# A change to a kernel

A Trainium2 kernel in raw Bass for eight cores. Each change is traced through the code before it is run; then its result is given, and at the end why.

## The inputs

From the reference program:

~~~python
D_MODEL = 1024
BATCH = 8
SEQ = 4096
DEPTH = 2
D_MIX = D_MODEL
D_A = D_MIX // 2
D_B = D_MIX - D_A
CHUNK = 128
H_A = 4
HD_A = D_A // H_A
H_B = 4
HD_B = D_B // H_B
CONV_W = 31
D_FF = 4 * D_MODEL
IN_COLS = 2 * D_A + 2 * D_B
EPS = 1e-6
def setup_inputs(seed: int = 0) -> dict:
    key = jax.random.key(seed)
    ks = jax.random.split(key, 20)
    f32 = jnp.float32
    nrm = lambda k, shape, scale: jax.random.normal(k, shape, f32) * scale
    return {
        "x": jax.random.normal(ks[0], (BATCH, SEQ, D_MODEL), f32),
        "norm1_g": 1.0 + nrm(ks[1], (DEPTH, D_MODEL), 0.05),
        "w_in": nrm(ks[2], (DEPTH, D_MODEL, IN_COLS), D_MODEL ** -0.5),
        "sgu_ln_g": 1.0 + nrm(ks[3], (DEPTH, D_A), 0.05),
        "sgu_ln_b": nrm(ks[4], (DEPTH, D_A), 0.02),
        "sgu_w": nrm(ks[5], (DEPTH, H_A, CHUNK, CHUNK), CHUNK ** -0.5),
        "sgu_b": 1.0 + nrm(ks[6], (DEPTH, H_A, CHUNK), 0.1),
        "conv_w": nrm(ks[7], (DEPTH, CONV_W, D_B), CONV_W ** -0.5),
        "conv_b": nrm(ks[8], (DEPTH, D_B), 0.02),
        "conv_ln_g": 1.0 + nrm(ks[9], (DEPTH, D_B), 0.05),
        "conv_ln_b": nrm(ks[10], (DEPTH, D_B), 0.02),
        "w_out": nrm(ks[11], (DEPTH, D_MIX, D_MODEL), D_MIX ** -0.5),
        "norm2_g": 1.0 + nrm(ks[12], (DEPTH, D_MODEL), 0.05),
        "w_ff1": nrm(ks[13], (DEPTH, D_MODEL, D_FF), D_MODEL ** -0.5),
        "w_ff2": nrm(ks[14], (DEPTH, D_FF, D_MODEL), D_FF ** -0.5),
        "final_g": 1.0 + nrm(ks[15], (D_MODEL,), 0.05),
    }
~~~

## The kernel

This version passes the check below. Parts that the changes do not touch are left out, as marked.

~~~python
import numpy as np
from contextlib import ExitStack
import concourse.bass as bass
import concourse.mybir as mybir
from concourse.bass_utils import run_bass_kernel_spmd
F32 = mybir.dt.float32
BF16 = mybir.dt.bfloat16
AF = mybir.ActivationFunctionType
ALU = mybir.AluOpType
AX = mybir.AxisListType
D = 1024
T = 4096
TB = 1024
# ... lines 14 to 18 left out
PH = 4
NM = TB // PH
NQ = (KW - 1 + PH - 1) // PH + 1
HALO = NQ - 1
NS = NQ * PH
O_G1, O_G2, O_GF, O_SLG, O_SLB, O_CB, O_CG, O_CBE = 0, 16, 32, 40, 48, 56, 88, 120
NPV = 152
T_WS, T_BIAS, T_TAP = 0, 1024, 2048
NPT = 2048 + 32 * NS
LI = 2
SLOTS = 8
FILLS = [("wi", 2), ("wi", 3), ("wi", 1), ("wi", 0)] + [("tap", g) for g in range(4)] + [("wo", 0), ("wo", 1)]
# ... lines 31 to 40 left out
def slot_of(i, *fill):
    return (i * NFILL + FILL_NO[fill]) % SLOTS
def done_with(i, fill):
    kind = fill[0]
    if kind == "wi":
        return {2: ("proj", i, 1, 3), 3: ("proj", i, 1, 3), 1: ("v", i, 7), 0: ("u", i, 3, 1)}[fill[1]]
    if kind == "tap":
        return ("conv", i, fill[1])
    if kind == "wo":
        return ("wout", i, 1, 4 * fill[1] + 3)
    if kind == "w1":
        return ("ff1", i, fill[1], 1, 4 * fill[2] + 3)
    return ("ff2", i, fill[1], 1, 4 * fill[2] + 3)
def slot_before(i, *fill):
    n = i * NFILL + FILL_NO[fill] - SLOTS
    return done_with(n // NFILL, FILLS[n % NFILL]) if n >= 0 else None
def following(na, nb):
    out = [[] for _ in range(na)]
    ia = ib = 0
    while ia < na or ib < nb:
        if ib >= nb or (ia < na and ia * nb <= ib * na):
# ... lines 62 to 66 left out
class Counts:
    def __init__(self, nc, stack, known):
        self.nc, self.stack, self.known = nc, stack, known
        self.handle, self.value, self.now = {}, {}, {}
    def sem(self, kind):
        if kind not in self.handle:
            self.handle[kind] = self.stack.enter_context(self.nc.semaphore("s_" + kind))
        return self.handle[kind]
    def tick(self, kind, *key, by=1):
        self.value[kind] = self.value.get(kind, 0) + by
        self.now[(kind,) + key] = self.value[kind]
        return self.sem(kind), by
    def dma(self, kind, *key):
        return self.tick(kind, *key, by=16)
# ... lines 81 to 83 left out
    def wait_ge(self, kind, *key):
        v = self.counts.known.get((kind,) + key)
        if v is None:
            assert not self.counts.known, (kind,) + key
            return
        if self.seen.get(kind, 0) < v:
            self.engine.wait_ge(self.counts.sem(kind), v)
            self.seen[kind] = v
def build_once(known):
    nc = bass.Bass("TRN2", target_bir_lowering=False)
    xT = nc.dram_tensor("xT", [D, T], F32, kind="ExternalInput").ap()
    w_in = nc.dram_tensor("w_in", [2 * D, 2048], F32, kind="ExternalInput").ap()
# ... lines 96 to 98 left out
    pv_d = nc.dram_tensor("pv", [128, NPV], F32, kind="ExternalInput").ap()
    pt_d = nc.dram_tensor("pt", [128, NPT], F32, kind="ExternalInput").ap()
# ... lines 101 to 106 left out
    C = Counts(nc, st, known)
# ... lines 108 to 110 left out
    H = sb("H", [128, 8, TB], BF16)
    MIX = sb("MIX", [128, 8, TB], BF16)
    U = sb("U", [128, 4, TB], BF16)
    VN = sb("VN", [128, 8, 512], BF16)
    Fb = sb("F", [128, 2, 8, 512], BF16)
    GP = sb("GP", [128, 4, PH, HALO + NM], BF16)
# ... lines 117 to 122 left out
    W = sb("W", [128, SLOTS, 8, 512], BF16)
    TP8 = sb("TP8", [128, 32, 128], BF16)
    NSF = sb("NSF", [128, 512], F32)
    PV = sb("PV", [128, NPV], F32)
    TAPS = sb("TAPS", [128, 32, NS], BF16)
    MASK = sb("MASK", [128, 32], BF16)
    WM = sb("WM", [128, 8, 128], BF16)
    ADD = sb("ADD", [128, 8, 128], F32)
    ONESB = sb("ONESB", [128, 128], BF16)
    SEL = sb("SEL", [128, 128], BF16)
    ONESJ = sb("ONESJ", [128, 128], BF16)
    NEGJ = sb("NEGJ", [128, 128], BF16)
    CBS = sb("CBS", [128, 8], F32)
# ... lines 136 to 143 left out
    def bank(b, n=1):
        return PSA[:, b * 512:(b + n) * 512]
# ... lines 146 to 150 left out
    PT = F_f32[:, 0:NPT]
    NJF = F_f32[:, NPT:NPT + 128]
# ... lines 153 to 156 left out
    def tsl(tt):
        return slice(tt * 512, (tt + 1) * 512)
# ... lines 159 to 162 left out
    def mixv(kc, tt):
        return MIX[:, kc, :].rearrange("p (j m) -> p j m", j=PH)[:, :, tt * 128:(tt + 1) * 128]
    def pvc(off, i):
        return PV[:, off + i: off + i + 1]
    def xs(dc, tt):
        return X[:, dc, tsl(tt)]
# ... lines 169 to 172 left out
    def tapflat(slot):
        return W[:, slot, :, :].rearrange("p a b -> p (a b)")
    def mean_ap(gi):
        return RT[:, gi // 2, (gi % 2) * NM:(gi % 2 + 1) * NM]
    relu_slots = [SIG[:, 0, :], SIG[:, 1, :], RT[:, 0, :], RT[:, 1, :]]
    NL = LI * NB
    def place(i):
        return i // LI, i % LI
    def is_last(i):
        return i % LI == LI - 1
    def has_more(i):
# ... lines 184 to 190 stand in the diff
    def expand(parts):
        return [(n, k) for n, c in parts for k in range(c)]
    def tensor_program():
        pe, on = nc.tensor, Waits(nc.tensor, C)
        emptied = {}
        turn = {"banks": [0, 1, 2, 3, 4, 5], "k": 0}
        def set_banks(banks):
# ... lines 198 to 202 left out
        def claim(b, *by):
            if b in emptied:
                on.wait_ge(*emptied[b])
            emptied[b] = by
        def weights_in(i, *fill):
            if i == 0 and fill[0] == "wi" and fill[1] >= 2:
                return
            if fill[0] == "tap":
                if i >= LI:
                    on.wait_ge("tapld%d" % fill[1], i)
                return
            on.wait_ge("w%d" % slot_of(i, *fill), i, fill)
        def norm_sum(i, n, tt, buf):
            b = 6 + tt
            claim(b, "ln", i, n, tt)
            for dc in range(8):
                on.wait_ge("sq", i, n, tt, dc)
                mm = pe.matmul(bank(b), lhsT=ONESB[:], rhs=sqbuf(buf, dc), start=(dc == 0), stop=(dc == 7))
            mm.then_inc(*C.tick("ss", i, n, tt))
        def gated(i, tt, gi):
            sv, sg = slot_of(i, "wi", 2), slot_of(i, "wi", 3)
            weights_in(i, "wi", 2)
# ... lines 225 to 245 stand in the diff
            b = V_BANK[tc]
            claim(b, "gv", i, tc)
            for dc in range(8):
                on.wait_ge("h", i, "n1", tc // 4, dc)
                mm = pe.matmul(bank(b), lhsT=H[:, dc, tc * 128:(tc + 1) * 128], rhs=W[:, s, dc, :],
                               start=(dc == 0), stop=(dc == 7))
            mm.then_inc(*C.tick("v", i, tc))
        def u_mm(i, cc, tt):
            s = slot_of(i, "wi", 0)
            weights_in(i, "wi", 0)
            b = U_BANK[cc][tt]
            claim(b, "ug", i, cc, tt)
            for dc in range(8):
                mm = pe.matmul(bank(b), lhsT=W[:, s, dc, cc * 128:(cc + 1) * 128], rhs=H[:, dc, tsl(tt)],
                               start=(dc == 0), stop=(dc == 7))
            mm.then_inc(*C.tick("u", i, cc, tt))
        def conv_mm(i, gi):
            l = i % LI
            tapf = tapflat(slot_of(i, "tap", gi))
# ... lines 265 to 268 left out
            for a in range(PH):
                b = b0 + a // 2
                if a % 2 == 0:
                    claim(b, "evac", i, gi)
                if i < LI:
                    on.wait_ge("taps", i, gi, a)
                    on.wait_ge("tap8", i, gi)
                o = bank(b)[:, (a % 2) * NM:(a % 2 + 1) * NM]
                for q in range(NQ):
                    lhs = tapf[:, (a * 8 + q) * 128:(a * 8 + q + 1) * 128] if q < 8 else TP8[:, (l * 4 + gi) * 4 + a, :]
                    mm = pe.matmul(o, lhsT=lhs, rhs=GP[:, gi, a, HALO - q:HALO - q + NM],
                                   start=(q == 0), stop=(q == NQ - 1))
            mm.then_inc(*C.tick("conv", i, gi))
        def conv_mean(i, gi):
            b = MEAN_BANK[gi]
            claim(b, "cmean", i, gi)
            on.wait_ge("csum", i, gi)
            pe.matmul(bank(b)[:, 0:NM], lhsT=NEGJ[:], rhs=CS[:, gi % 2, :], start=True,
                      stop=True).then_inc(*C.tick("mean", i, gi))
        def conv_var(i, pair):
            b = VAR_BANK[pair]
            claim(b, "cln", i, pair)
            for k in range(2):
                on.wait_ge("csq", i, 2 * pair + k)
                for a in range(PH):
                    mm = pe.matmul(bank(b)[:, k * NM:(k + 1) * NM], lhsT=ONESJ[:],
                                   rhs=SQ[:, k, a * NM:(a + 1) * NM], start=(a == 0), stop=(a == PH - 1))
            mm.then_inc(*C.tick("var", i, pair))
        def sgu_mm(i, h, cg):
            l = i % LI
            b = SGU_BANK[h][cg]
            claim(b, "sgu1", i, h, cg)
            for k in range(4):
                tc = cg * 4 + k
                on.wait_ge("vn", i, tc)
                mm = pe.matmul(bank(b)[:, k * 128:(k + 1) * 128], lhsT=VN[:, tc, h * 128:(h + 1) * 128],
                               rhs=WM[:, l * 4 + h, :], start=True, stop=True)
            mm.then_inc(*C.tick("sgu", i, h, cg))
        def wout_mm(i, tt, dco, b, kcs):
            s = slot_of(i, "wo", dco // 4)
            weights_in(i, "wo", dco // 4)
            for kc in kcs:
                if kc < 4:
                    on.wait_ge("sgu2", i, kc, tt)
                else:
                    on.wait_ge("gather%d" % (kc - 4), i)
                mm = pe.matmul(bank(b), lhsT=W[:, s, kc, (dco % 4) * 128:(dco % 4 + 1) * 128], rhs=mixv(kc, tt),
                               start=(kc == 0), stop=(kc == 7))
            if kcs[-1] == 7:
                mm.then_inc(*C.tick("wout", i, tt, dco))
                wout_bank[(i, tt, dco)] = b
        def wout_whole(i, tt, dco):
            b = next_bank()
            claim(b, "xo", i, tt, dco)
            wout_mm(i, tt, dco, b, range(8))
        def ff1_mm(i, q, tt, hc):
            s = slot_of(i, "w1", q, hc // 4)
            weights_in(i, "w1", q, hc // 4)
            b = next_bank()
            claim(b, "f", i, q, tt, hc)
            ff1_bank[(i, q, tt, hc)] = b
            for dc in range(8):
                on.wait_ge("h", i, "n2", tt, dc)
                mm = pe.matmul(bank(b), lhsT=W[:, s, dc, (hc % 4) * 128:(hc % 4 + 1) * 128], rhs=H[:, dc, tsl(tt)],
                               start=(dc == 0), stop=(dc == 7))
            mm.then_inc(*C.tick("ff1", i, q, tt, hc))
        def ff2_mm(i, q, tt, dco):
            s = slot_of(i, "w2", q, dco // 4)
            weights_in(i, "w2", q, dco // 4)
            b = next_bank()
            claim(b, "xf", i, q, tt, dco)
            ff2_bank[(i, q, tt, dco)] = b
            for hc in range(8):
                on.wait_ge("f", i, q, tt, hc)
                mm = pe.matmul(bank(b), lhsT=W[:, s, hc, (dco % 4) * 128:(dco % 4 + 1) * 128], rhs=Fb[:, tt, hc, :],
                               start=(hc == 0), stop=(hc == 7))
            mm.then_inc(*C.tick("ff2", i, q, tt, dco))
        on.wait_ge("sel")
        claim(0, "jones")
        pe.matmul(bank(0)[:, 0:128], lhsT=SEL[:], rhs=SEL[:], start=True, stop=True).then_inc(*C.tick("selmm"))
        on.wait_ge("ones")
        norm_sum(0, "n1", 0, "u")
        for i in range(NL):
            more, last = has_more(i), is_last(i)
# ... lines 353 to 359 stand in the diff
                        norm_sum(i, "n1", 1, "u")
                    if carry[k][0] == "fs":
                        norm_sum(i - 1, "nf", 1, "v")
            for gi in range(4):
                gated(i, 1, gi)
# ... lines 365 to 376 stand in the diff
            v_mm(i, 0)
            conv_mm(i, 0)
            v_mm(i, 1)
            conv_mean(i, 0)
            conv_mm(i, 1)
            v_mm(i, 2)
# ... lines 383 to 402 left out
            for dco in range(7):
# ... lines 404 to 406 left out
                claim(OUT_BANK[dco], "xo", i, 0, dco)
# ... lines 408 to 413 left out
            norm_sum(i, "n2", 0, "v")
            for dco in range(1, 8):
                wout_whole(i, 1, dco)
            for q in range(3):
                for hc in range(8):
                    ff1_mm(i, q, 0, hc)
                    if q == 0 and hc == 0:
                        norm_sum(i, "n2", 1, "u")
                for hc in range(8):
                    ff1_mm(i, q, 1, hc)
                pre = expand([("sq", 8), ("ss", 1)]) if more and q == 2 else []
                fol = following(16, len(pre))
                for k in range(16):
                    ff2_mm(i, q, k // 8, k % 8)
                    for j in fol[k]:
                        if pre[j][0] == "ss":
                            norm_sum(i + 1, "n1", 0, "u")
# ... lines 431 to 436 left out
            for hc in range(8):
                ff1_mm(i, 3, 1, hc)
                for j in fol[hc]:
                    if side[j][0] == "fs":
                        norm_sum(i, "nf", 0, "v")
                    elif side[j][0] == "ss0":
                        norm_sum(i + 1, "n1", 0, "u")
                    elif side[j][0] == "ss1":
                        norm_sum(i + 1, "n1", 1, "u")
            for dco in range(8):
                ff2_mm(i, 3, 1, dco)
        norm_sum(NL - 1, "nf", 1, "v")
    def side_of(i):
        if not is_last(i):
            return expand([("ss0", 1), ("h0", 8)])
        return expand([("fs", 1), ("fx", 10)] + ([("sq1", 8), ("ss1", 1)] if has_more(i) else []))
    def scalar_program():
        act, on = nc.scalar, Waits(nc.scalar, C)
        def square(i, n, tt, dc, src, buf):
# ... lines 456 to 468 stand in the diff
                        on.wait_ge("ss", i, "n2" if tt == 0 else "nf", 0)
# ... lines 470 to 479 stand in the diff
            on.wait_ge("ss", i, n, tt)
            if free is not None:
                on.wait_ge(*free)
            act.activation(out=ns, in_=bank(6 + tt), func=AF.Ln, bias=EPSC[:], scale=1.0 / D).then_inc(*C.tick("ln", i, n, tt))
            on.wait_ge("ln", i, n, tt)
            act.activation(out=ns, in_=ns, func=AF.Exp, scale=-0.5).then_inc(*C.tick("rstd", i, n, tt))
        def rstd1(i, tt):
            rstd(i, "n1", tt, NSD[:, tt, :], ("h", i - 1, "n2", tt, 7) if i else None)
# ... lines 488 to 492 left out
        def tanh(i, tt, gi):
            on.wait_ge("proj", i, tt, gi)
            if tt == 0 and gi < 2 and i > 0:
                on.wait_ge("f", i - 1, 3, 1, 7)
            elif tt or gi >= 2:
                on.wait_ge("glu", i, *((tt, gi - 2) if gi >= 2 else (0, gi + 2)))
            act.activation(out=SIG[:, gi % 2, :], in_=bank(proj_banks.get((i, tt, gi), (0, 0))[1]), func=AF.Sigmoid
                           ).then_inc(*C.tick("tanh", i, tt, gi))
        def v_gelu(i, tc):
            on.wait_ge("v", i, tc)
            if i == 0:
                on.wait_ge("add")
                on.wait_ge("wm")
                on.wait_ge("tapcast")
            elif tc == 0:
                on.wait_ge("ff2", i - 1, 3, 1, 7)
            act.activation(out=gv(tc), in_=bank(V_BANK[tc]), func=AF.Gelu).then_inc(*C.tick("gv", i, tc))
        def u_gelu(i, cc, tt):
            on.wait_ge("u", i, cc, tt)
            if cc == 0:
                on.wait_ge("ss", i, "n1", 1)
            act.activation(out=U[:, cc, tsl(tt)], in_=bank(U_BANK[cc][tt]),
                           func=AF.Gelu).then_inc(*C.tick("ug", i, cc, tt))
        def conv_mean(i, gi):
# ... lines 517 to 519 left out
            act.activation(out=mean_ap(gi), in_=bank(MEAN_BANK[gi])[:, 0:NM],
                           func=AF.Identity).then_inc(*C.tick("cmean", i, gi))
        def conv_sq(i, gi):
# ... lines 523 to 525 left out
            elif i > 0:
                on.wait_ge("sgu2", i - 1, 3, 1)
            act.activation(out=SQ[:, gi % 2, :], in_=cc_buf(gi), func=AF.Square).then_inc(*C.tick("csq", i, gi))
        def ln_conv(i, p):
# ... lines 530 to 532 left out
            act.activation(out=RT[:, p, :], in_=bank(VAR_BANK[p]), func=AF.Ln, bias=EPSC[:],
# ... lines 534 to 555 left out
        def relu(i, q, tt, hc):
# ... lines 557 to 559 left out
                p = k - 4
                on.wait_ge("f", i, p // 16, (p // 8) % 2, p % 8)
            elif k < 2:
                on.wait_ge("silu", i, 2)
            else:
                on.wait_ge("cnorm", i, 3)
            act.activation(out=relu_slots[k % 4], in_=bank(ff1_bank.get((i, q, tt, hc), 0)),
# ... lines 567 to 587 stand in the diff
            for gi in range(4):
                tanh(i, 1, gi)
            warm(AF.Gelu)
            v_gelu(i, 0)
            v_gelu(i, 1)
            conv_mean(i, 0)
            conv_sq(i, 0)
# ... lines 595 to 624 left out
            for dco in range(8):
                square(i, "n2", 0, dco, xs, "v")
            square(i, "n2", 1, 0, xs, "u")
            n2_rstd(i, 0)
            for dco in range(1, 8):
                square(i, "n2", 1, dco, xs, "u")
            for q in range(3):
# ... lines 632 to 637 left out
                if more and q == 2:
                    for dc in range(8):
                        square(i + 1, "n1", 0, dc, ms, "u")
                    rstd(i + 1, "n1", 0, NSD[:, 0, :], ("h", i, "n2", 0, 7))
            for hc in range(8):
                relu(i, 3, 0, hc)
            for dco in range(8):
                if last:
                    square(i, "nf", 0, dco, xs, "v")
                else:
                    square(i + 1, "n1", 0, dco, xs, "u")
            side = side_of(i)
            fol = following(8, len(side))
            for hc in range(8):
                relu(i, 3, 1, hc)
                for j in fol[hc]:
                    what, dc = side[j]
                    if what == "fs":
                        rstdf(i, 0)
                    elif what == "sq1":
                        square(i + 1, "n1", 1, dc, ms, "u")
                    elif what == "ss0":
                        rstd1(i + 1, 0)
                    elif what == "ss1":
                        rstd1(i + 1, 1)
            for dco in range(8):
                if last:
                    square(i, "nf", 1, dco, xs, "v")
                else:
                    square(i + 1, "n1", 1, dco, xs, "u")
        rstdf(NL - 1, 1)
    def vector_program():
        dve, on = nc.vector, Waits(nc.vector, C)
        def norm_h(i, n, tt, dc, src):
            l = i % LI
            on.wait_ge("pv", 0)
            on.wait_ge("rstd", i, n, tt)
            if n == "n2":
                on.wait_ge("u", i, 3, tt)
            elif i > 0:
                on.wait_ge("ff1", i - 1, 3, tt, 7)
            if src is ms:
                on.wait_ge("xm%d" % dc, i, tt)
            ho, ns, xa = H[:, dc, tsl(tt)], NSD[:, tt, :], src(dc, tt)
            dve.scalar_tensor_tensor(out=ho, in0=xa, scalar=pvc(O_G1 if n == "n1" else O_G2, l * 8 + dc), in1=ns,
                                     op0=ALU.mult, op1=ALU.mult).then_inc(*C.tick("h", i, n, tt, dc))
        def final_x(i, tt, dc):
# ... lines 685 to 687 left out
            dve.scalar_tensor_tensor(out=xs(dc, tt), in0=xs(dc, tt), scalar=pvc(O_GF, dc), in1=NSF[:], op0=ALU.mult,
# ... lines 689 to 692 left out
        def gate(i, tt, gi):
            on.wait_ge("tanh", i, tt, gi)
            if i and not is_last(i):
                on.wait_ge("h", i, "n1", 1, 7)
            if i and is_last(i):
                on.wait_ge("wout", i - 1, 1, 7)
            dve.tensor_tensor(out=phases(mixv(4 + gi, tt)), in0=chunks(SIG[:, gi % 2, :]),
                              in1=chunks(bank(proj_banks.get((i, tt, gi), (0, 0))[0])), op=ALU.mult).then_inc(*C.tick("glu", i, tt, gi))
        def taps(i, k):
            l, gi, a = i % LI, k // 5, k % 5 - 1
            if a < 0:
                lg = l * 16 + gi * 4
                on.wait_ge("mask")
                on.wait_ge("tapcast")
                dve.tensor_tensor(out=TP8[:, lg:lg + 4, :].rearrange("p g (c s) -> p g c s", c=32),
                                  in0=TAPS[:, lg:lg + 4, 32:36].unsqueeze(2).to_broadcast([128, 4, 32, 4]),
                                  in1=MASK[:].unsqueeze(1).unsqueeze(3).to_broadcast([128, 4, 32, 4]),
                                  op=ALU.mult).then_inc(*C.tick("tap8", i, gi))
                return
            before = slot_before(i, "tap", gi)
            if before is not None:
                on.wait_ge(*before)
                n = i * NFILL + FILL_NO[("tap", gi)] - SLOTS
                on.wait_ge("ws%d" % slot_of(i, "tap", gi), n)
            lg = l * 4 + gi
            out = tapflat(slot_of(i, "tap", gi))[:, a * 1024:(a + 1) * 1024].rearrange("p (q c s) -> p q c s", c=32, s=PH)
            dve.tensor_tensor(out=out, in0=TAPS[:, lg * 4 + a, 0:32].rearrange("p (q s) -> p q s", s=PH).unsqueeze(2)
                              .to_broadcast([128, 8, 32, PH]),
# ... lines 721 to 727 stand in the diff
                            in_=PT[:, T_TAP:T_TAP + 32 * NS]).then_inc(*C.tick("tapcast"))
            dve.tensor_reduce(out=CBS[:], in_=PV[:, O_CB:O_CB + 32].rearrange("p (g a) -> p g a", a=PH), op=ALU.add,
# ... lines 730 to 742 stand in the diff
        def conv_red(i, gi):
            l, b0 = i % LI, 4 + 2 * (gi % 2)
            on.wait_ge("conv", i, gi)
            if gi >= 2:
                on.wait_ge("mean", i, gi - 2)
            elif i > 0:
                on.wait_ge("mean", i - 1, gi + 2)
            dve.tensor_reduce(out=CS[:, gi % 2, :], in_=bank(b0, 2).rearrange("p (a m) -> p m a", a=PH), op=ALU.add,
                              axis=AX.X).then_inc(*C.tick("csum", i, gi))
            dve.tensor_copy(out=TAIL[:, l, gi], in_=GP[:, gi, :, NM:NM + HALO]).then_inc(*C.tick("tail", i, gi))
        def conv_evac(i, gi):
            l, b0 = i % LI, 4 + 2 * (gi % 2)
            on.wait_ge("cmean", i, gi)
            if i == 0:
                on.wait_ge("cbc")
            elif gi == 0:
                on.wait_ge("wout", i - 1, 1, 7)
                if not is_last(i):
                    on.wait_ge("h", i, "n1", 1, 7)
            if gi == 2:
                on.wait_ge("glu", i, 1, 3)
            if gi == 3:
                on.wait_ge("h", i, "n1", 1, 7)
            cc = cc_buf(gi)
            for a in range(PH):
                k = (l * 4 + gi) * 4 + a
                e = dve.scalar_tensor_tensor(out=cc[:, a * NM:(a + 1) * NM],
                                             in0=bank(b0 + a // 2)[:, (a % 2) * NM:(a % 2 + 1) * NM],
                                             scalar=CBC[:, k:k + 1], in1=mean_ap(gi), op0=ALU.add, op1=ALU.add)
            e.then_inc(*C.tick("evac", i, gi))
        def conv_norm(i, gi):
# ... lines 774 to 776 left out
            rs = mean_ap(gi).unsqueeze(1).to_broadcast([128, PH, NM])
            dve.tensor_tensor(out=c3, in0=c3, in1=rs, op=ALU.mult).then_inc(*C.tick("cnorm", i, gi))
        def v_stat(i, tc):
            on.wait_ge("gv", i, tc)
            if i > 0:
                on.wait_ge("vln", i - 1, tc // 4)
            dve.bn_stats(out=ST[:, tc, :], in_=gv(tc)).then_inc(*C.tick("vst", i, tc))
            on.wait_ge("vst", i, tc)
# ... lines 785 to 793 stand in the diff
        def sgu(i, h, cg):
            l = i % LI
            k = (cg * 4 + h) % 2
            on.wait_ge("sgu", i, h, cg)
            on.wait_ge("add")
            on.wait_ge("var", i, 1)
# ... lines 800 to 803 left out
            dve.scalar_tensor_tensor(out=tmp.rearrange("p (i t) -> p i t", i=4),
                                     in0=bank(SGU_BANK[h][cg]).rearrange("p (i t) -> p i t", i=4),
                                     scalar=pvc(O_SLG, l * 4 + h),
                                     in1=ADD[:, l * 4 + h, :].unsqueeze(1).to_broadcast([128, 4, 128]),
                                     op0=ALU.mult, op1=ALU.add).then_inc(*C.tick("sgu1", i, h, cg))
            on.wait_ge("sgu1", i, h, cg)
            on.wait_ge("ug", i, h, cg)
            on.wait_ge("silu", i, 1)
            dve.tensor_tensor(out=phases(mixv(h, cg)), in0=chunks(tmp), in1=chunks(U[:, h, tsl(cg)]),
                              op=ALU.mult).then_inc(*C.tick("sgu2", i, h, cg))
# ... lines 814 to 820 stand in the diff
                              in0=bank(wout_bank.get((i, tt, dco), 0)).rearrange("p (j c m) -> p c j m", j=PH, c=4),
                              op=ALU.add).then_inc(*C.tick("xo", i, tt, dco))
        def ff1_mul(i, q, tt, hc):
            on.wait_ge("relu", i, q, tt, hc)
            if q:
                on.wait_ge("ff2", i, q - 1, tt, 7)
            else:
                on.wait_ge("vn", i, 7)
            dve.tensor_tensor(out=Fb[:, tt, hc, :], in0=bank(ff1_bank.get((i, q, tt, hc), 0)),
                              in1=relu_slots[(q * 16 + tt * 8 + hc) % 4], op=ALU.mult).then_inc(*C.tick("f", i, q, tt, hc))
        def ff2_add(i, q, tt, dco):
# ... lines 832 to 837 left out
            dve.tensor_tensor(out=xs(dco, tt), in0=bank(ff2_bank.get((i, q, tt, dco), 0)), in1=xs(dco, tt),
                              op=ALU.add).then_inc(*C.tick("xf", i, q, tt, dco))
        dve.memset(ONESB[:], 1.0).then_inc(*C.tick("ones"))
        dve.memset(EPSC[:], EPS).then_inc(*C.tick("eps"))
        on.wait_ge("selmm")
        for t, v in ((ONESJ[:], 1.0), (NEGJ[:], -1.0 / 128)):
# ... lines 844 to 849 stand in the diff
            on.wait_ge("tailzero")
            for gi in range(4):
                if i > 0:
                    on.wait_ge("conv", i - 1, gi)
                    on.wait_ge("gout%d" % gi, i - 1)
                if i >= LI:
                    on.wait_ge("tail", i - LI, gi)
            dve.tensor_copy(out=GP[:, :, :, 0:HALO], in_=TAIL[:, l]).then_inc(*C.tick("halo", i))
            carry = expand(carry_of(i))
# ... lines 859 to 885 stand in the diff
            v_stat(i, 1)
            conv_red(i, 1)
            conv_evac(i, 1)
            v_stat(i, 2)
            conv_red(i, 2)
            v_stat(i, 3)
# ... lines 892 to 913 left out
            for dco in range(1, 6):
                wout_add(i, 1, dco)
                if dco >= 2:
                    norm_h(i, "n2", 0, 2 * dco - 4, xs)
                    norm_h(i, "n2", 0, 2 * dco - 3, xs)
            wout_add(i, 1, 6)
            wout_add(i, 1, 7)
            for q in range(3):
                fol = following(8, 9)
                for hc in range(8):
                    ff1_mul(i, q, 0, hc)
                    if q == 0:
                        for k in fol[hc]:
                            if k:
                                norm_h(i, "n2", 1, k - 1, xs)
# ... lines 929 to 934 left out
            for dco in range(8):
                ff2_add(i, 3, 0, dco)
                if more:
                    norm_h(i + 1, "n1", 0, dco, ms)
            side = side_of(i)
            fol = following(8, len(side))
            for hc in range(8):
                ff1_mul(i, 3, 1, hc)
                for j in fol[hc]:
                    what, k = side[j]
                    if what == "fx":
                        final_step(i, 0, k)
                    elif what == "h0":
                        norm_h(i + 1, "n1", 0, k, xs)
            for dco in range(8):
                ff2_add(i, 3, 1, dco)
                if more:
                    norm_h(i + 1, "n1", 1, dco, ms)
        for k in range(10):
            final_step(NL - 1, 1, k)
    def pool_program():
        gp, on = nc.gpsimd, Waits(nc.gpsimd, C)
        src_of = {
            "wi": lambda l, f: w_in[l * D:(l + 1) * D, f[1] * 512:(f[1] + 1) * 512],
# ... lines 959 to 962 left out
        def consts():
            gp.memset(MASK[:], 1.0).then_inc(*C.tick("mz", 0))
            on.wait_ge("mz", 0)
            gp.affine_select(out=MASK[:], in_=MASK[:], pattern=[[-PH, 32]], compare_op=ALU.is_ge, fill=0.0, base=0,
                             channel_multiplier=1).then_inc(*C.tick("mz", 1))
            on.wait_ge("mz", 1)
            gp.affine_select(out=MASK[:], in_=MASK[:], pattern=[[PH, 32]], compare_op=ALU.is_ge, fill=0.0, base=PH - 1,
                             channel_multiplier=-1).then_inc(*C.tick("mask"))
            gp.memset(TAIL[:], 0.0).then_inc(*C.tick("tailzero"))
            on.wait_ge("pt", 0)
            on.wait_ge("mask")
            on.wait_ge("tailzero")
            for j in range(PH):
# ... lines 976 to 978 left out
                w = gp.affine_select(out=WM[rows].rearrange("p a (j m) -> p a j m", j=PH),
                                     in_=PT[rows, T_WS:T_WS + 1024].rearrange("p (a j m) -> p a j m", a=8, j=PH),
                                     pattern=[[0, 8], [1, PH], [PH, 32]], compare_op=ALU.is_ge, fill=0.0, base=-j,
                                     channel_multiplier=-PH)
                w.then_inc(*(C.tick("wmq", j) if j < PH - 1 else C.tick("wm")))
        gp.memset(SEL[:], 0.0).then_inc(*C.tick("sz"))
        on.wait_ge("sz")
        gp.affine_select(out=SEL[:].rearrange("p (c j) -> p c j", j=PH), in_=SEL[:].rearrange("p (c j) -> p c j", j=PH),
                         pattern=[[0, 32], [1, PH]], compare_op=ALU.not_equal, fill=1.0, base=0,
                         channel_multiplier=-1).then_inc(*C.tick("sel"))
        for i in range(NL):
            l = i % LI
            for fill in FILLS:
                if fill[0] == "tap":
# ... lines 993 to 1008 stand in the diff
                    on.wait_ge(*before)
                if fill == ("wo", 0):
                    on.wait_ge("spread3", i)
                elif fill == ("w1", 0, 1):
                    on.wait_ge("gather3", i)
                n = i * NFILL + FILL_NO[fill] - SLOTS
                if 0 <= n < LI * NFILL and FILLS[n % NFILL][0] != "tap":
                    on.wait_ge("ws%d" % s, n)
                if i >= LI:
                    on.wait_ge("ws%d" % slot_of(l, *fill), l * NFILL + FILL_NO[fill])
                    gp.dma_start(out=tapflat(s), in_=wbd[l, FILL_NO[fill]]).then_inc(*C.dma("w%d" % s, i, fill))
                    continue
                gp.dma_start(out=W[:, s, :, :], in_=src).then_inc(*C.dma("w%d" % s, i, fill))
                if i == 0 and fill == ("wi", 0):
                    consts()
    def sync_program():
        sp, on = nc.sync, Waits(nc.sync, C)
        def x_load(i, tt, dc):
            nb = i // LI
# ... lines 1028 to 1034 stand in the diff
            if tt == 0:
                on.wait_ge("wout", i - 1, 1, 7)
            else:
                on.wait_ge("h", i, "n1", 0, dc)
            sp.dma_start(out=ms(dc, tt), in_=xT[dc * 128:(dc + 1) * 128, t0:t0 + 512]).then_inc(*C.dma("xm%d" % dc, i, tt))
        def spread_out(i, gi):
            on.wait_ge("glu", i, 1, gi)
            sp.dma_start(out=spd[gi].rearrange("a (c j) m -> (a c) (j m)", j=PH),
                         in_=MIX[:, 4 + gi, :]).then_inc(*C.dma("sout%d" % gi, i))
        def spread_in(i, gi):
# ... lines 1045 to 1048 left out
            sp.dma_start(out=GP[:, gi, :, HALO:HALO + NM],
                         in_=spd[gi].rearrange("a p m -> p a m")).then_inc(*C.dma("spread%d" % gi, i))
        def gather_out(i, gi):
            on.wait_ge("silu", i, gi)
            sp.dma_start(out=gad[gi].rearrange("a p m -> p a m"),
                         in_=GP[:, gi, :, HALO:HALO + NM]).then_inc(*C.dma("gout%d" % gi, i))
        def gather_in(i, gi):
            on.wait_ge("gout%d" % gi, i)
            sp.dma_start(out=MIX[:, 4 + gi, :],
                         in_=gad[gi].rearrange("a (c j) m -> (a c) (j m)", j=PH)).then_inc(*C.dma("gather%d" % gi, i))
# ... lines 1059 to 1066 stand in the diff
        def out_store(i, tt, hf):
            nb = i // LI
            c0 = nb * TB + tt * 512
# ... lines 1070 to 1081 stand in the diff
                for gi in range(4):
                    on.wait_ge(*slot_before(i, "tap", gi))
                    on.wait_ge("tapst%d" % gi, i % LI)
                    s = slot_of(i, "tap", gi)
                    sp.dma_start(out=tapflat(s), in_=tapd[(i % LI) * 4 + gi]).then_inc(*C.dma("tapld%d" % gi, i))
            if i >= LI and i % LI == 0:
                for hf in range(2):
                    out_store(i - 1, 1, hf)
                for dc in range(8):
                    x_load(i, 0, dc)
            for gi in range(4):
# ... lines 1093 to 1095 left out
                if i < LI:
                    on.wait_ge("taps", i, gi, PH - 1)
                    sp.dma_start(out=tapd[(i % LI) * 4 + gi],
                                 in_=tapflat(slot_of(i, "tap", gi))).then_inc(*C.dma("tapst%d" % gi, i))
# ... lines 1100 to 1103 left out
            if i < LI:
                for cg in (2, 3, 1, 0):
                    keep(i, "wi", cg)
# ... lines 1107 to 1131 left out
            if is_last(i):
                for hf in range(2):
                    out_store(i, 0, hf)
        for hf in range(2):
            out_store(NL - 1, 1, hf)
        for tt in range(2):
            for hf in range(2):
                on.wait_ge("out%d%d" % (tt, hf), NL - 1)
    proj_banks, wout_bank, ff1_bank, ff2_bank = {}, {}, {}, {}
# ... lines 1141 to 1147 left out
    return nc, C.now
# ... lines 1149 to 1152 left out
def prep_shared(inp):
    f = lambda a: np.ascontiguousarray(np.asarray(a, dtype=np.float32))
    pv = np.zeros((128, NPV), np.float32)
    pv[:, O_G1:O_G1 + 16] = f(inp["norm1_g"]).reshape(2, 8, 128).transpose(2, 0, 1).reshape(128, 16)
    pv[:, O_G2:O_G2 + 16] = f(inp["norm2_g"]).reshape(2, 8, 128).transpose(2, 0, 1).reshape(128, 16)
    pv[:, O_GF:O_GF + 8] = f(inp["final_g"]).reshape(8, 128).T
    pv[:, O_SLG:O_SLG + 8] = f(inp["sgu_ln_g"]).reshape(8, 128).T
    pv[:, O_SLB:O_SLB + 8] = f(inp["sgu_ln_b"]).reshape(8, 128).T
    def phase(a):
        return np.repeat(f(a).reshape(32, 32).T, PH, axis=0)
    pv[:, O_CB:O_CB + 32] = phase(inp["conv_b"])
    pv[:, O_CG:O_CG + 32] = phase(inp["conv_ln_g"])
    pv[:, O_CBE:O_CBE + 32] = phase(inp["conv_ln_b"])
    pt = np.zeros((128, NPT), np.float32)
    order = np.arange(128).reshape(32, PH).T.reshape(128)
    pt[:, T_WS:T_WS + 1024] = f(inp["sgu_w"])[:, :, order][:, :, :, order].transpose(3, 0, 1, 2).reshape(128, 1024)
    pt[:, T_BIAS:T_BIAS + 1024] = np.broadcast_to(f(inp["sgu_b"])[:, :, order].reshape(1, 1024), (128, 1024))
# ... lines 1170 to 1173 left out
    pt[:, T_TAP:] = tp.reshape(128, 32 * NS)
    return {
        "w_in": f(inp["w_in"]).reshape(2 * D, 2048),
# ... lines 1177 to 1179 left out
        "pv": pv,
        "pt": pt,
    }
_CACHE = {}
def kernel(**inputs):
# ... lines 1185 to 1191 left out
    for b in range(B):
        m = dict(shared)
        m["xT"] = np.ascontiguousarray(x[b].reshape(T // 128, 32, PH, D).transpose(3, 0, 2, 1).reshape(D, T))
        in_maps.append(m)
    res = run_bass_kernel_spmd(nc, in_maps, core_ids=list(range(B)))
# ... lines 1197 to 1201 left out
~~~

## The check

Each version is built for the chip and then run in the instruction-level simulator with its race detector on. The run must end, and the outputs must be finite and agree with the reference within bounds. A version can fail by a data race, a semaphore race, a deadlock, NaN or inf, wrong values, a read of memory that it has not written, or a refusal by the build. The simulator fills memory that was never written with NaN and refuses most reads of bytes that still belong to an earlier tile. The race detector takes semaphore waits and drains, with what follows from them, as order. Queue order serves between TensorE's matmuls and transposes, except in the row-tile case below; on another engine it does not order a compute instruction's write after an earlier compute instruction's read, whatever the distance. It also counts as data races, when nothing orders them, two engines on one PSUM bank and 32-partition quadrant, reads included; two matmuls from different row tiles of one tiling mode into one bank and quadrant; and two Pool instructions in which different Q7 cores both read or both write the same 16 partitions, the cores being counted from each operand's start partition. A wait on an engine's compute instruction covers its earlier compute instructions. Most reads of SBUF or PSUM bytes last written under another tensor's name are refused, padding included.

## Change 1, to the kernel above

~~~diff
--- before.py
+++ after.py
@@ -184,7 +184,7 @@
         return is_last(i) and i + 1 < NL
     def carry_of(i):
         if i == 0:
-            return [("sq1", 8), ("ss1", 1), ("h1", 8)]
+            return []
         if i % LI:
             return [("ss1", 1), ("h1", 8)]
         return [("fs", 1), ("fx", 10), ("xr", 8)]
@@ -225,21 +225,32 @@
             weights_in(i, "wi", 3)
             bv = next_bank()
             claim(bv, "glu", i, tt, gi)
-            if i == 0:
-                on.wait_ge("wq%d" % gi, i, 2)
             for dc in range(8):
                 on.wait_ge("h", i, "n1", tt, dc)
                 pe.matmul(bank(bv), lhsT=W[:, sv, dc, gi * 128:(gi + 1) * 128], rhs=H[:, dc, tsl(tt)],
                           start=(dc == 0), stop=(dc == 7))
             bg = next_bank()
             claim(bg, "tanh", i, tt, gi)
-            if i == 0:
-                on.wait_ge("wq%d" % gi, i, 3)
             for dc in range(8):
                 mm = pe.matmul(bank(bg), lhsT=W[:, sg, dc, gi * 128:(gi + 1) * 128], rhs=H[:, dc, tsl(tt)],
                                start=(dc == 0), stop=(dc == 7))
             mm.then_inc(*C.tick("proj", i, tt, gi))
             proj_banks[(i, tt, gi)] = (bv, bg)
+        def gated_first(tt):
+            sv, sg = slot_of(0, "wi", 2), slot_of(0, "wi", 3)
+            for gi in range(4):
+                proj_banks[(0, tt, gi)] = (2 * gi, 2 * gi + 1)
+                claim(2 * gi, "glu", 0, tt, gi)
+                claim(2 * gi + 1, "tanh", 0, tt, gi)
+            for dc in range(8):
+                on.wait_ge("wk%d" % dc, 0)
+                on.wait_ge("h", 0, "n1", tt, dc)
+                for gi in range(4):
+                    for b, s in ((2 * gi, sv), (2 * gi + 1, sg)):
+                        mm = pe.matmul(bank(b), lhsT=W[:, s, dc, gi * 128:(gi + 1) * 128], rhs=H[:, dc, tsl(tt)],
+                                       start=(dc == 0), stop=(dc == 7))
+                    if dc == 7:
+                        mm.then_inc(*C.tick("proj", 0, tt, gi))
         def v_mm(i, tc):
             s = slot_of(i, "wi", 1)
             weights_in(i, "wi", 1)
@@ -353,7 +364,10 @@
             set_banks([0, 1, 2, 3, 4, 5])
             carry = expand(carry_of(i))
             fol = following(4, len(carry))
-            for gi in range(4):
+            if i == 0:
+                gated_first(0)
+                norm_sum(0, "n1", 1, "v")
+            for gi in range(4 if i else 0):
                 gated(i, 0, gi)
                 for k in fol[gi]:
                     if carry[k][0] == "ss1":
@@ -365,12 +379,12 @@
             if i == 0:
                 on.wait_ge("cbs")
                 on.wait_ge("njf")
-                claim(5, "cbc")
-                pe.matmul(bank(5)[:, 0:8], lhsT=NJF, rhs=CBS[:], start=True, stop=True).then_inc(*C.tick("cbm"))
+                claim(2, "cbc")
+                pe.matmul(bank(2)[:, 0:8], lhsT=NJF, rhs=CBS[:], start=True, stop=True).then_inc(*C.tick("cbm"))
                 on.wait_ge("wm")
                 for hf in range(2):
-                    claim(4 - hf, "add")
-                    pe.matmul(bank(4 - hf), lhsT=ONESB[:], rhs=WM[:, hf * 4:hf * 4 + 4, :].rearrange("p a t -> p (a t)"),
+                    claim(6 + hf, "add")
+                    pe.matmul(bank(6 + hf), lhsT=ONESB[:], rhs=WM[:, hf * 4:hf * 4 + 4, :].rearrange("p a t -> p (a t)"),
                               start=True, stop=True).then_inc(*C.tick("wsum", hf))
             if i < LI:
                 on.wait_ge("jones")
@@ -456,13 +470,15 @@
             if src is ms:
                 on.wait_ge("xm%d" % dc, i, tt)
             elif i == 0 and n == "n1":
-                on.wait_ge("x%d" % dc, 0, tt)
+                on.wait_ge("x%d%d" % (tt, dc), 0)
             elif n == "n2":
                 on.wait_ge("xo", i, tt, dc)
             else:
                 on.wait_ge("xf", i if n == "nf" else i - 1, 3, tt, dc)
             if dc == 0:
-                if buf == "v":
+                if i == 0 and n == "n1":
+                    pass
+                elif buf == "v":
                     if n == "n2":
                         on.wait_ge("sgu", i, 3, 1)
                     else:
@@ -470,10 +486,8 @@
                 else:
                     if n == "n2":
                         on.wait_ge("sgu2", i, 3, 1)
-                    elif i > 0:
+                    else:
                         on.wait_ge("ss", *((i - 1, "n2", 1) if tt == 0 else (i, "n1", 0)))
-                    elif tt == 1:
-                        on.wait_ge("ss", i, "n1", 0)
             act.activation(out=sqbuf(buf, dc), in_=src(dc, tt), func=AF.Square).then_inc(*C.tick("sq", i, n, tt, dc))
         def rstd(i, n, tt, ns, free=None):
             on.wait_ge("eps")
@@ -567,21 +581,22 @@
                            func=AF.Relu).then_inc(*C.tick("relu", i, q, tt, hc))
         def n2_rstd(i, tt):
             rstd(i, "n2", tt, NSD[:, tt, :], ("silu", i, 3))
-        on.wait_ge("pv", 0)
         for dc in range(8):
             square(0, "n1", 0, dc, xs, "u")
         rstd1(0, 0)
+        for dc in range(8):
+            square(0, "n1", 1, dc, xs, "v")
         for i in range(NL):
             more, last = has_more(i), is_last(i)
             carry = expand(carry_of(i))
             fol = following(4, len(carry))
             for gi in range(4):
                 tanh(i, 0, gi)
+                if i == 0 and gi == 3:
+                    rstd1(0, 1)
                 for k in fol[gi]:
                     what, dc = carry[k]
-                    if what == "sq1":
-                        square(i, "n1", 1, dc, xs, "u")
-                    elif what == "ss1":
+                    if what == "ss1":
                         rstd1(i, 1)
                     elif what == "fs":
                         rstdf(i - 1, 1)
@@ -721,7 +736,8 @@
                               in1=MASK[:].unsqueeze(1).unsqueeze(3).to_broadcast([128, 8, 32, PH]),
                               op=ALU.mult).then_inc(*C.tick("taps", i, gi, a))
         def cast_taps():
-            on.wait_ge("pt", 0)
+            on.wait_ge("pv", 0)
+            on.wait_ge("ptap", 0)
             dve.tensor_scalar(out=NJF, in0=ONESJ[:], scalar1=-1.0 / 128, scalar2=None,
                               op0=ALU.mult).then_inc(*C.tick("njf"))
             dve.tensor_copy(out=TAPS[:].rearrange("p a s -> p (a s)"),
@@ -730,13 +746,14 @@
                               axis=AX.X).then_inc(*C.tick("cbs"))
         def late_consts():
             on.wait_ge("cbm")
+            on.wait_ge("pt", 0)
             dve.tensor_tensor(out=CBC[:].rearrange("p (g a) -> p g a", a=PH),
                               in0=PV[:, O_CB:O_CB + 32].rearrange("p (g a) -> p g a", a=PH),
-                              in1=bank(5)[:, 0:8].unsqueeze(2).to_broadcast([128, 8, PH]),
+                              in1=bank(2)[:, 0:8].unsqueeze(2).to_broadcast([128, 8, PH]),
                               op=ALU.add).then_inc(*C.tick("cbc"))
             on.wait_ge("wsum", 1)
             for lh in range(8):
-                o = dve.scalar_tensor_tensor(out=ADD[:, lh, :], in0=bank(4 - lh // 4)[:, (lh % 4) * 128:(lh % 4 + 1) * 128],
+                o = dve.scalar_tensor_tensor(out=ADD[:, lh, :], in0=bank(6 + lh // 4)[:, (lh % 4) * 128:(lh % 4 + 1) * 128],
                                              scalar=pvc(O_SLB, lh), in1=PT[:, T_BIAS + lh * 128:T_BIAS + (lh + 1) * 128],
                                              op0=ALU.mult, op1=ALU.add)
             o.then_inc(*C.tick("add"))
@@ -785,9 +802,11 @@
             dve.bn_aggr(out=MV[:, tc, :], in_=ST[:, tc, :]).then_inc(*C.tick("vstat", i, tc))
         def v_norm(i, tc):
             on.wait_ge("vrstd", i, tc // 4)
-            if i > 0 and is_last(i - 1):
+            if i == 0:
+                on.wait_ge("ss", 0, "n1", 1)
+            elif is_last(i - 1):
                 on.wait_ge("ss", i - 1, "nf", 1)
-            elif i > 0:
+            else:
                 on.wait_ge("ss", i - 1, "n2", 0)
             dve.tensor_scalar(out=VN[:, tc, :], in0=gv(tc), scalar1=MV[:, tc, 0:1], scalar2=RV[:, tc:tc + 1],
                               op0=ALU.subtract, op1=ALU.mult).then_inc(*C.tick("vn", i, tc))
@@ -814,7 +833,7 @@
         def wout_add(i, tt, dco):
             on.wait_ge("wout", i, tt, dco)
             if i % LI == 0:
-                on.wait_ge("x%d" % dco, i, tt)
+                on.wait_ge("x%d%d" % (tt, dco), i)
             else:
                 on.wait_ge("sq", i, "n1", tt, dco)
             dve.tensor_tensor(out=chunks(xs(dco, tt)), in1=chunks(xs(dco, tt)),
@@ -844,6 +863,9 @@
             dve.tensor_scalar(out=t, in0=bank(0)[:, 0:128], scalar1=v, scalar2=None, op0=ALU.mult).then_inc(*C.tick("jones"))
         for dc in range(8):
             norm_h(0, "n1", 0, dc, xs)
+        cast_taps()
+        for k in range(10):
+            taps(0, k)
         for i in range(NL):
             nb, l = place(i)
             more, last = has_more(i), is_last(i)
@@ -859,27 +881,27 @@
             fol = following(4, len(carry))
             for gi in range(4):
                 gate(i, 0, gi)
+                if i == 0 and gi == 3:
+                    for dc in range(8):
+                        norm_h(0, "n1", 1, dc, xs)
                 for k in fol[gi]:
                     what, dc = carry[k]
                     if what == "h1":
                         norm_h(i, "n1", 1, dc, xs)
                     elif what == "fx":
                         final_step(i - 1, 1, dc)
-            extra = list(range(20)) if nb == 0 else []
-            if i == 0:
-                extra = [-1] + extra + [-2]
+            extra = list(range(20 if i else 0)) if nb == 0 else []
             fol = following(11, len(extra))
             stage = [0, -1, 1, -1, -1, 2, -1, -1, 3, -1, -1]
             for k in range(11):
                 if stage[k] >= 0:
                     gate(i, 1, stage[k])
                 for j in fol[k]:
-                    if extra[j] == -1:
-                        cast_taps()
-                    elif extra[j] == -2:
-                        late_consts()
-                    else:
-                        taps(i, extra[j])
+                    taps(i, extra[j])
+            if i == 0:
+                late_consts()
+                for k in range(10, 20):
+                    taps(0, k)
             conv_red(i, 0)
             v_stat(i, 0)
             conv_evac(i, 0)
@@ -993,16 +1015,12 @@
                     continue
                 s = slot_of(i, *fill)
                 src = src_of[fill[0]](l, fill).rearrange("(kc p) c -> p kc c", p=128)
+                if i == 0 and fill == ("wi", 2):
+                    for kc in range(8):
+                        gp.dma_start(out=W[:, s:s + 2, kc, :],
+                                     in_=w_in[kc * 128:(kc + 1) * 128, 1024:2048].rearrange("p (a c) -> p a c", a=2)).then_inc(*C.dma("wk%d" % kc, 0))
+                    on.wait_ge("x17", 0)
                 if i == 0 and fill[0] == "wi" and fill[1] >= 2:
-                    if fill[1] == 2:
-                        continue
-                    for q in range(4):
-                        for c2 in (3, 2):
-                            src = src_of["wi"](0, ("wi", c2)).rearrange("(kc p) c -> p kc c", p=128)
-                            gp.dma_start(out=W[:, slot_of(0, "wi", c2), :, q * 128:(q + 1) * 128],
-                                         in_=src[:, :, q * 128:(q + 1) * 128]).then_inc(*C.dma("wq%d" % q, 0, c2))
-                            if c2 == 3:
-                                C.now[("wq%d" % q, 0, 3)] = 32
                     continue
                 before = slot_before(i, *fill)
                 if before is not None:
@@ -1028,7 +1046,7 @@
             if i > 0:
                 on.wait_ge("out%d%d" % (tt, dc // 4), i - 1)
             t0 = nb * TB + tt * 512
-            sp.dma_start(out=xs(dc, tt), in_=xT[dc * 128:(dc + 1) * 128, t0:t0 + 512]).then_inc(*C.dma("x%d" % dc, i, tt))
+            sp.dma_start(out=xs(dc, tt), in_=xT[dc * 128:(dc + 1) * 128, t0:t0 + 512]).then_inc(*C.dma("x%d%d" % (tt, dc), i))
         def x_ahead(i, tt, dc):
             nb = i // LI
             t0 = nb * TB + tt * 512
@@ -1059,8 +1077,8 @@
         def keep(i, *fill):
             n, s = i * NFILL + FILL_NO[fill], slot_of(i, *fill)
             if i == 0 and fill[0] == "wi" and fill[1] >= 2:
-                for q in range(4):
-                    on.wait_ge("wq%d" % q, 0, fill[1])
+                for kc in range(8):
+                    on.wait_ge("wk%d" % kc, 0)
             else:
                 on.wait_ge("w%d" % s, i, fill)
             sp.dma_start(out=wbd[i, FILL_NO[fill]], in_=tapflat(s)).then_inc(*C.dma("ws%d" % s, n))
@@ -1070,12 +1088,14 @@
             on.wait_ge("fin", i, tt, hf * 4 + 3)
             dst = outT.rearrange("(dc p) t -> p dc t", p=128)[:, hf * 4:hf * 4 + 4, c0:c0 + 512]
             sp.dma_start(out=dst, in_=X[:, hf * 4:hf * 4 + 4, tsl(tt)]).then_inc(*C.dma("out%d%d" % (tt, hf), i))
+        sp.dma_start(out=PV[:], in_=pv_d).then_inc(*C.dma("pv", 0))
         for dc in range(8):
             x_load(0, 0, dc)
-        sp.dma_start(out=PV[:], in_=pv_d).then_inc(*C.dma("pv", 0))
+        sp.dma_start(out=PT[:, T_TAP:], in_=pt_d[:, T_TAP:]).then_inc(*C.dma("ptap", 0))
+        on.wait_ge("wk4", 0)
         for dc in range(8):
             x_load(0, 1, dc)
-        sp.dma_start(out=PT, in_=pt_d).then_inc(*C.dma("pt", 0))
+        sp.dma_start(out=PT[:, 0:T_TAP], in_=pt_d[:, 0:T_TAP]).then_inc(*C.dma("pt", 0))
         for i in range(NL):
             more = has_more(i)
             if i >= LI:
~~~

### Trace

1. Hunks in order.
 - `carry_of(0)` becomes empty.
 - `gated` loses its `wq` waits. `gated_first(0)` is added: eight open banks 0..7, waits on `wk0..7`.
 - PE loop: `gated_first(0)`, then `norm_sum(0,"n1",1,"v")`.
 - `cbm` moves to bank 2, the `wsum` pair to banks 6 and 7.
 - `square`: semaphore `x<tt><dc>`, no buffer wait at layer 0 n1.
 - ACT: `pv` wait removed; tt 1 squares go to "v" early; `rstd1(0,1)` after `tanh(0,0,3)`.
 - `cast_taps` waits `pv`, `ptap`. `late_consts` waits `pt` and reads banks 2, 6, 7.
 - `v_norm` waits `ss(0,n1,1)`. `wout_add` takes the new x names.
 - DVE: `cast_taps()` and `taps(0,0..9)` move ahead of the layer loop; `late_consts` and taps 10..19 follow the gates.
 - Pool: eight `wk` DMAs, then a wait on `x17`.
 - SP: PV first, `ptap`, wait `wk4`, x for tt 1, then the rest of PT.

2. Weights. `slot_of(0,"wi",2)` = 0 and `("wi",3)` = 1, so `W[:, 0:2, kc, :]` is [128,2,512]. The source, columns 1024:2048 split by `a=2`, gives 1024:1536 to slot 0 and 1536:2048 to slot 1, as `src_of["wi"]` does. The fp32 to bf16 cast is issued from GpSimd, where the Trainium skill's DMA page puts casting DMAs. Each kc has its own semaphore at 16. PE waits `wk0` at dc 0, `wk4` at dc 4, `wk7` at dc 7; `gated(0,1,gi)` follows on the same engine. `keep` waits all eight. This closes.

3. Can the startup deadlock? Pool issues all eight `wk` before waiting `x17`; SP waits only `wk4` before issuing x for tt 1. Neither `wk` nor `x1*` needs a compute engine. `mask` comes from Pool after `x17`, so DVE's `taps(0,0)` stalls but is released. No cycle there.

4. Banks in `gated_first`. `claim(0)` waits `jones`. `claim(6)` waits `ln(0,n1,0)`, from the earlier `norm_sum`. Each bank holds one group with `start=(dc == 0)`, so interleaving clears no neighbour. `proj` ticks 1..4 at dc 7. Then `norm_sum(0,"n1",1,"v")` claims bank 7, waiting `tanh(0,0,3)`. ACT reaches that tanh after the tt 1 squares, and `tanh(0,0,2)` needs `glu(0,0,0)`. DVE issues its gates after taps 0..9, which need no PE result. Then `rstd1(0,1)` waits `ss`, and DVE `norm_h(0,n1,1)` follows gate 3. All advance.

5. Banks 2, 6, 7 later. `gated(0,1)` takes banks 0,1,2,3,4,5,0,1 if the rotation starts at 0; whatever the rotation, `claim(2,"cbc")` waits the bank's last recorded reader. `claim(6,"add")` waits `glu(0,0,3)`, and `claim(7,"add")` waits `ln(0,n1,1)`. `conv_mm(0,1)` claims 6 and 7 and so waits `add`. DVE runs all four gates, then `late_consts`, then taps 10..19, so `add` does not depend on `conv`. Closed.

6. Buffer "v". The definition of `sqbuf` is left out; the waits on `sgu` suggest VN for "v", and the `sgu2` waits suggest U for "u". If so, `v_norm` overwrites VN after `on.wait_ge("ss", 0, "n1", 1)`, the PE's last read of those squares. `u_gelu` waits the same `ss`, which covers the earlier `ss(0,n1,0)` on PE. Closed by those waits.

7. PT. Columns 2048:3200 come with `ptap`, waited in `cast_taps`. Columns 0:2048 come with `pt`, waited in `consts` and now in `late_consts`. NJF at 3200:3328 lies outside both. `v_gelu` at layer 0 still waits `add`, `wm`, `tapcast`. Closed.

8. The ACT wait on `pv` is gone. ACT's later reads of PV come after `tanh`, which waits `proj`, which waits `h`, and `norm_h` begins with `on.wait_ge("pv", 0)`. Ordered transitively.

9. x semaphores: `x00..x17` replace a shared pair; `square` and `wout_add` name `(i)` as `x_load` records it. DVE's read of `xs(dc,1)` in `norm_h` follows `rstd(0,n1,1)`, then `ss`, then `sq`, then `x1<dc>`. Closed.

10. Moved `cast_taps`. Its first instruction is `dve.tensor_scalar(out=NJF, in0=ONESJ[:], ...)`. ONESJ is written on the same engine by `for t, v in ((ONESJ[:], 1.0), (NEGJ[:], ...))`, with a `jones` tick. What puts the read after the write? DVE waits printed between the two are those of `norm_h(0,"n1",0,dc)`, that is `pv` and `rstd(0,n1,0)`, and those of `cast_taps`, `pv` and `ptap`. None is `jones`.

11. Does `rstd(0,n1,0)` bring `jones` with it? The chain is ACT `rstd`, waiting `eps` and `ss`; PE `norm_sum(0,"n1",0,"u")`, waiting `sel`, `ones` and the `sq` ticks; ACT squares, waiting `x0<dc>`. `ones` and `eps` are memsets ahead of the `jones` pair, so they cover nothing later. PE first waits `jones` at `claim(0, ...)` inside `gated_first`, which comes after that `norm_sum` and feeds `proj`, not `rstd`. `pv` and `ptap` come from SP, which has waited on nothing from DVE.

12. Before the change, `cast_taps` came after `gate(0,1,0)`, which waits `tanh`, which waits `proj`. PE had by then claimed bank 0 and waited `jones`, so the order arrived by that chain. The move removes it.

13. Is queue order enough? The Trainium skill's VectorE page says the DRAIN does not make a same-engine read-after-write safe and that a semaphore is wanted; it also says one intervening DVE op removed the measured staleness. Here NEGJ and eight `norm_h` intervene, so the values would likely be right. The check, however, takes semaphore waits and drains as order and grants queue order to TensorE. Other self-reads in this code wait even at distance: `cbc` in `conv_evac`, `add` in `sgu`, `tapcast` in `taps`. The ONESJ read stands unordered, though a detector tolerant of distant reads would let it through.

14. Remaining moved work: `taps` waits `mask` and `tapcast`; tap slots 4..7 have no predecessor since n < 0. CBS is read by PE behind `cbs`. No further fault appears.

15. Forecast: the likeliest failure is a data race on ONESJ between DVE's `jones` write and the NJF read, present on every schedule because no wait joins them. No deadlock or wrong value is expected ahead of it. The doubt is whether the detector counts a same-engine read this far behind its write.

Verdict before the run: it fails with a data race (chance of passing: 41 in 100).

### Result

The version failed with a data race.

~~~text
RaceCondition: Single-core race (core 0)
READ(ONESJ) without proper synchronization with prior op WRITE(ONESJ) which is DVE instruction #3, but this READ is only synchronized with DVE instructions through #2.
Prior Instruction I-19118 : DVE TensorScalarPtr out=[dt.bfloat16@ONESJ_set:[[128, 128], [1, 128]]] in=[dt.float32@ps_set:[[4096, 128], [1, 128]], 1] op0=AluOpType.mult reverse0=False op1=AluOpType.bypass reverse1=False apply_transpose=False is_tensor_scalar_addr=False is_scalar_tensor_tensor=False is_tensor_tensor_scan=False negate_second_output=False  update:S[s_jones]++1
Current Instruction I-19131 : DVE TensorScalarPtr out=[dt.float32@F_set+3200:[[4096, 128], [1, 128]]] in=[dt.bfloat16@ONESJ_set:[[128, 128], [1, 128]], -0.0078125] op0=AluOpType.mult reverse0=False op1=AluOpType.bypass reverse1=False apply_transpose=False is_tensor_scalar_addr=False is_scalar_tensor_tensor=False is_tensor_tensor_scan=False negate_second_output=False  update:S[s_njf]++1
~~~

## Trying a fix

Steps 10 to 13 found this fault: I-19131 is the NJF read of ONESJ moved forward with `cast_taps()`, I-19118 the ONESJ write, DVE instruction #3, while its waits cover only #2. The repair can supply a `jones` wait before that read; placing it in `cast_taps` keeps the move.

~~~diff
--- before.py
+++ after.py
@@ -737,4 +737,5 @@
                               op=ALU.mult).then_inc(*C.tick("taps", i, gi, a))
         def cast_taps():
+            on.wait_ge("jones")
             on.wait_ge("pv", 0)
             on.wait_ge("ptap", 0)
~~~

`jones` is ticked once by each of the two writes, and its recorded count of 2 covers the ONESJ write before NJF is computed. Both increments come from earlier DVE instructions that depend only on `selmm`, so no cycle arises, and no space is added. The remaining risk is a second fault hidden behind this one, in the moved buffer `v` squares or the startup DMAs, whose surrounding definitions are partly left out; the printed waits appear to close those. Chance of passing: 84 in 100.

The patched version passed the check.

The run confirms that no data race remains on ONESJ and that no other fault shows in this check; the patched version was not run on a chip. The added wait cures the fault and keeps all of change 1. It orders VectorE after two of its own earlier writes. The remark on buffer `v` rested partly on left-out lines, as the forecast said.

## Why change 1 failed

The check takes semaphore waits and drains as order and, among compute instructions, grants queue order only to TensorE, so a VectorE read of what VectorE wrote needs a wait or an explicit drain. Before the change `cast_taps` ran after `gate(0, 1, 0)`, whose `tanh` and `proj` waits led back to PE's wait for `jones` at bank 0.

On a chip. The Trainium skill's VectorE page agrees that a same-engine read-after-write is unsafe by itself, but says one intervening DVE op removed the measured staleness. Here the NEGJ write and eight `norm_h` lie between, so likely only the checker objects (not run).

The trace in hindsight. The forecast was right. Steps 10 and 11 decided it, and step 12 named the lost order correctly.

Step 9 is false where it says the new names "replace a shared pair": the old name was `"x%d" % dc`, eight semaphores, each shared by the two halves; sixteen replace them. Its conclusion is unharmed.

Step 13's doubt whether a read at that distance counts is settled: it does. Steps 5 and 6 rested partly on left-out lines (`next_bank`, `sqbuf`). The patched version keeps those changes and passes, so this check found no second fault there.

To carry over. When a block is moved earlier on VectorE, list each buffer it reads that the same engine wrote, and each it writes that the same engine read or wrote, and find the semaphore chain that ordered the pair at the old place; if it ran through work now later and no other chain of waits or drain orders the pair, an explicit wait or drain is needed.
